# A change to a kernel

A Trainium2 kernel in Tile for eight cores. Each change is traced through the code before it is run; then its result is given, and at the end why.

## The inputs

From the reference program:

~~~python
D_MODEL = 1024
BATCH = 1
SEQ = 256
DEPTH = 2
CHUNK = 64
N_EVEN = (DEPTH + 1) // 2
N_ODD = DEPTH // 2
EPS = 1e-6
NEG_INF = -1e30
FOX_HEADS = 8
FOX_HEAD_DIM = 64
FOX_WIDTH = FOX_HEADS * FOX_HEAD_DIM
Q_BLOCK = 2 * CHUNK
POOL_WINDOWS = (2, 4, 8, 16)
POOL_GROUPS = 4
POOL_GROUP_DIM = 128
POOL_WIDTH = POOL_GROUPS * POOL_GROUP_DIM
EVEN_IN_WIDTH = 3 * FOX_WIDTH + FOX_HEADS + POOL_WIDTH
EVEN_MIX_WIDTH = FOX_WIDTH + POOL_WIDTH
SSM_WIDTH = D_MODEL
SSM_GROUP = 16
SSM_GROUPS = SSM_WIDTH // SSM_GROUP
SSM_STATE = 64
DT_MIN = 1e-3
DT_MAX = 1e-1
D_FF = 2816
N_EXPERTS = 8
TOP_K = 2
kernel_name = "hybrid_fox_pool_s5_moe_trunk"
~~~

The reference program's inputs, by name, type and shape, before any split over the cores:

~~~text
x: bfloat16 [1, 256, 1024]
even_mix_norm: bfloat16 [1, 1024]
even_w_in: bfloat16 [1, 1024, 2056]
even_b_forget: bfloat16 [1, 8]
even_w_pool: bfloat16 [1, 4, 128, 128]
even_pool_scale: bfloat16 [1, 512]
even_w_out: bfloat16 [1, 1024, 1024]
even_ffn_norm: bfloat16 [1, 1024]
even_ffn_w1: bfloat16 [1, 1024, 2816]
even_ffn_w3: bfloat16 [1, 1024, 2816]
even_ffn_w2: bfloat16 [1, 2816, 1024]
odd_mix_norm: bfloat16 [1, 1024]
odd_w_in: bfloat16 [1, 1024, 1024]
ssm_a_re: bfloat16 [1, 64, 64]
ssm_a_im: bfloat16 [1, 64, 64]
ssm_log_dt: bfloat16 [1, 64]
ssm_b_re: bfloat16 [1, 64, 64, 16]
ssm_b_im: bfloat16 [1, 64, 64, 16]
ssm_c_re: bfloat16 [1, 64, 16, 64]
ssm_c_im: bfloat16 [1, 64, 16, 64]
ssm_d: bfloat16 [1, 1024]
odd_w_glu_a: bfloat16 [1, 1024, 1024]
odd_w_glu_b: bfloat16 [1, 1024, 1024]
odd_moe_norm: bfloat16 [1, 1024]
router_w: bfloat16 [1, 1024, 8]
router_b: bfloat16 [1, 8]
expert_w1: bfloat16 [1, 8, 1024, 2816]
expert_w3: bfloat16 [1, 8, 1024, 2816]
expert_w2: bfloat16 [1, 8, 2816, 1024]
final_norm: bfloat16 [1024]
~~~

## The kernel

This version passes the check below. Parts that the changes do not touch are left out, as marked.

~~~python
import numpy as np
import ml_dtypes
import concourse.bass as bass
from concourse import mybir
AX = ("core_a", "core_b", "hbm")
def input_shard_spec():
    return {
        "even_w_out": (None, None, AX),
        "even_ffn_w1": (None, None, AX),
        "even_ffn_w3": (None, None, AX),
        "even_ffn_w2": (None, AX, None),
        "odd_w_in": (None, None, AX),
        "odd_w_glu_a": (None, None, AX),
        "odd_w_glu_b": (None, None, AX),
        "ssm_a_re": (None, AX, None),
        "ssm_a_im": (None, AX, None),
        "ssm_log_dt": (None, AX),
        "ssm_b_re": (None, AX, None, None),
        "ssm_b_im": (None, AX, None, None),
        "ssm_c_re": (None, AX, None, None),
        "ssm_c_im": (None, AX, None, None),
        "ssm_d": (None, AX),
        "router_w": (None, AX, None),
        "expert_w1": (None, None, None, AX),
        "expert_w3": (None, None, None, AX),
        "expert_w2": (None, None, AX, None),
    }
Q = 8
C = 256 // Q
NL = Q + 1 + C
def _nlist():
    n = np.concatenate([np.arange(Q + 1), Q * np.arange(C)]).astype(np.float32)
    return np.tile(n[None, :], (128, 1))
def _tables():
    i = np.arange(128)
    ident = (i[:, None] == i[None, :]).astype(np.float32)
    tri = np.concatenate([(i[:, None] <= i[None, :]).astype(np.float32), np.ones((128, 128), np.float32)], 1)
    mask = np.where(i[None, :] <= i[:, None], 0.0, -1e30).astype(np.float32)
    iota = np.tile(np.arange(1, 257, dtype=np.float32)[None, :], (128, 1))
    stri = (i[:, None] < i[None, :]).astype(np.float32)
    cb = np.concatenate([ident, tri, mask, iota, stri, _nlist()], 1).astype(ml_dtypes.bfloat16)
    t = np.arange(256)
    mw = np.zeros((4, 256, 256), np.float32)
    for g, w in enumerate((2, 4, 8, 16)):
        d = t[None, :] - t[:, None]
        mw[g] = np.where((d >= 0) & (d < w), 1.0 / np.minimum(t + 1, w)[None, :], 0.0) - (d == 0)
    return cb, mw.reshape(1024, 256).astype(np.float16)
WB = 12
DEPTH = 2.2
GATES = [30, 34, 57, 64, 83, 93]
def kernel(tc, ins, outs):
    nc = tc.nc
    bf, f32, hf = mybir.dt.bfloat16, mybir.dt.float32, mybir.dt.float16
    AF, ALU = mybir.ActivationFunctionType, mybir.AluOpType
    out = outs[0]
    V, A, T, G, SP = nc.vector, nc.scalar, nc.tensor, nc.gpsimd, nc.sync
    cbn, mwn = _tables()
    cb_d = nc.inline_tensor(cbn, name="cbt")
    mw_d = nc.inline_tensor(mwn, name="mwt")
    with tc.sbuf_pool(name="c", bufs=1) as cp, tc.psum_pool(name="ps", bufs=1) as pp, tc.manual_schedule():
        cnt = [0]
        def sb(shape, dt, name, tag=None, bufs=1):
            if tag is None:
                return cp.tile(shape, dt, name=name)
            return cp.tile(shape, dt, name=name, tag=tag, bufs=bufs)
        def bank(i, name, dt=f32):
            return pp.tile([128, 512 if dt == f32 else 1024], dt, name=name, offset=2048 * i)
        def ps4(name, i=0):
            return pp.tile([128, 4, 512], f32, name=name, offset=2048 * i)
        queue = []
        pend, held = [], []
        def load(dst, src, us):
            pend.append((dst, src, us))
        def flush(n, after=None):
            if after is not None:
                held[:] = [after]
            while pend and len(queue) < n:
                issue(*pend.pop(0))
        def issue(dst, src, us):
            ins_ = SP.dma_start(out=dst, in_=src)
            if held:
                tc.add_manual_dep(ins_.ins, held.pop().ins.name,
                                  mybir.DependencyInfo(mybir.DependencyClass.Sync, mybir.DependencyReason.DATA), reason="hold")
            acc = 0.0
            for j in range(len(queue) - 1, -1, -1):
                if acc >= DEPTH:
                    tc.add_manual_dep(ins_.ins, queue[j][0].ins.name,
                                      mybir.DependencyInfo(mybir.DependencyClass.Sync, mybir.DependencyReason.DATA), reason="pace")
                    break
                acc += queue[j][1]
            queue.append((ins_, us))
        xt = sb([128, 2, 1024], bf, "xt", "h4", 5)
        for a in range(2):
            issue(xt[:, a, :], ins["x"][0, 128 * a:128 * a + 128, :], 0.8)
        pid = SP.partition_id()
        ident_t = sb([128, 128], bf, "ident_t")
        A.dma_start(out=ident_t[:], in_=cb_d[:, 0:128])
        ident = ident_t[:]
        gv = sb([128, 128], bf, "gv")
        V.memset(gv[:], 0.0)
        A.dma_start(out=gv[0:8, :], in_=ins["even_mix_norm"][0].rearrange("(k p) -> k p", p=128))
        A.dma_start(out=gv[32:36, :], in_=ins["even_pool_scale"][0].rearrange("(k p) -> k p", p=128))
        cb = sb([128, 768 + NL], bf, "cb")
        tri = cb[:, 0:256]
# ... lines 105 to 109 left out
        wv = sb([128, 8, 129], bf, "wv")
        w_in = ins["even_w_in"][0].rearrange("(k p) c -> p k c", p=128)
        load(wv[:, :, 128:129], w_in[:, :, bass.ds(pid + 1536, 1)], 0.45)
        load(wq[:, :, 0:64], w_in[:, :, bass.ds(pid * 64, 64)], 0.73)
        load(wq[:, :, 64:128], w_in[:, :, bass.ds(pid * 64 + 512, 64)], 0.73)
        load(wv[:, :, 64:128], w_in[:, :, bass.ds(pid * 64 + 1544, 64)], 0.73)
        load(wv[:, :, 0:64], w_in[:, :, bass.ds(pid * 64 + 1024, 64)], 0.73)
        load(cb[:], cb_d[:, 128:896 + NL], 0.63)
        bfo = sb([128, 1], bf, "bfo")
        load(bfo[:], ins["even_b_forget"][:, bass.ds(pid, 1)].partition_broadcast(128), 0.1)
        wpl = sb([128, 4, 128], bf, "wpl", "k1", 6)
        load(wpl[:], ins["even_w_pool"][0].rearrange("g c d -> c g d"), 0.73)
        mw = sb([128, 2, 256], hf, "mw", "k1", 6)
        pid2 = SP.snap(pid // 2)
        load(mw[:], mw_d[bass.ds(pid2 * 256, 256), :].rearrange("(a p) s -> p a s", p=128), 0.4)
        wout = sb([128, 8, 128], bf, "wout")
        load(wout[0:64, :, :], ins["even_w_out"][0, 0:512, :].rearrange("(r p) f -> p r f", p=64), 0.73)
        wop = sb([128, 4, 128], bf, "wop", "k1", 6)
        load(wop[:], ins["even_w_out"][0, 512:1024, :].rearrange("(g p) f -> p g f", p=128), 0.73)
        xs = sb([128, 2, 128], bf, "xs")
        load(xs[:], ins["x"][0].rearrange("(a p) f -> p a f", p=128)[:, :, bass.ds(pid * 128, 128)], 0.37)
        gms = sb([128, 3], bf, "gms")
        for i, n in enumerate(["even_ffn_norm", "odd_mix_norm", "odd_moe_norm"]):
            load(gms[:, i:i + 1], ins[n][0].rearrange("(p o) -> p o", o=1)[bass.ds(pid * 128, 128), :], 0.06)
        def kp(ap):
            return ap.rearrange("(k p) f -> p k f", p=128)
        def load8(dst, src, us):
            for h in range(4):
                load(dst[:, 2 * h:2 * h + 2], kp(src)[:, 2 * h:2 * h + 2], us / 4)
        FT = [(0, 128), (128, 128), (256, 96)]
        def load_w2(dst, src, offs):
            for i, (o, m) in enumerate(offs):
                p0 = 128 - m if offs is FE else 0
                load(dst[p0:p0 + m, i, :], src[o:o + m, :], 0.8 * m / 128)
        FE = [(0, 128), (128, 128), (256, 96)]
        fw1 = sb([128, 8, 352], bf, "fw1", "w13", WB)
        load8(fw1, ins["even_ffn_w1"][0], 2.18)
        sc = sb([128, 3, 4], bf, "sc")
        for i, n in enumerate(["ssm_a_re", "ssm_a_im"]):
            load(sc[:, i, :], ins[n][0].rearrange("(t g) s -> (g s) t", g=2), 0.2)
        for g in range(2):
            load(sc[64 * g:64 * g + 64, 2, :],
                 ins["ssm_log_dt"][0].rearrange("(t g) -> g t", g=2)[g:g + 1, :].to_broadcast([64, 4]), 0.11)
        sB = sb([128, 2, 4, 16], bf, "sB")
        cn = sb([128, 2, 2, 64], bf, "cn")
        for i, n in enumerate(["re", "im"]):
            load(sB[:, i], ins["ssm_b_" + n][0].rearrange("(t g) s h -> (g s) t h", g=2), 0.2)
            load(cn[:, i], ins["ssm_c_" + n][0].rearrange("g h s -> (g h) s").unsqueeze(1).to_broadcast([128, 2, 64]), 0.18)
        dD = sb([128, 1], bf, "dD")
        load(dD[:], ins["ssm_d"][0].rearrange("(p o) -> p o", o=1), 0.06)
        fw3 = sb([128, 8, 352], bf, "fw3", "w13", WB)
        load8(fw3, ins["even_ffn_w3"][0], 2.18)
        fw2 = sb([128, 3, 1024], bf, "fw2", "w2", 6)
        load_w2(fw2, ins["even_ffn_w2"][0], FT)
        wodd = sb([128, 8, 128], bf, "wodd", "k2", 5)
        load8(wodd, ins["odd_w_in"][0], 1.46)
        wga = sb([128, 8, 128], bf, "wga", "k2", 5)
        wgb = sb([128, 8, 128], bf, "wgb", "k2", 5)
        load8(wgb, ins["odd_w_glu_b"][0], 1.46)
        load8(wga, ins["odd_w_glu_a"][0], 1.46)
        rwb = sb([128, 8], bf, "rwb")
        load(rwb[:], ins["router_w"][0], 0.06)
        rbb = sb([128, 8], bf, "rbb")
        load(rbb[:], ins["router_b"][0:1, :].to_broadcast([128, 8]), 0.06)
        gfb = sb([128, 128], bf, "gfb")
        load(gfb[:], ins["final_norm"].rearrange("(o f) -> o f", o=1)[:, bass.ds(pid * 128, 128)].to_broadcast([128, 128]), 0.2)
        ew = []
        for e in range(8):
            e1 = sb([128, 8, 352], bf, "e1_%d" % e, "w13", WB)
            load8(e1, ins["expert_w1"][0, e], 2.18)
            e3 = sb([128, 8, 352], bf, "e3_%d" % e, "w13", WB)
            load8(e3, ins["expert_w3"][0, e], 2.18)
            e2 = sb([128, 3, 1024], bf, "e2_%d" % e, "w2", 6)
            load_w2(e2, ins["expert_w2"][0, e], [(0, 128), (128, 128), (224, 128)])
            ew.append((e1, e3, e2))
        onesb = sb([128, 128], bf, "onesb")
        identf = sb([128, 128], f32, "identf")
        identh = sb([128, 128], hf, "identh")
        nhalf = sb([128, 2], f32, "nhalf")
        ck = sb([1, 4], mybir.dt.int32, "ck")
        ones8 = sb([128, 8], f32, "ones8")
        zb = sb([128, 1], bf, "zb")
        xst = sb([128, 4, 2, C + 1], hf, "xst")
        ca0 = sb([128, 1, 2, 4, 2, 16], hf, "ca0")
        mb = sb([128, Q, 2, 4, 2, 16], hf, "mb", "h4", 5)
        zm = sb([128, 1], f32, "zm")
        mixr = sb([128, 8, 256], hf, "mixr")
        x1r = sb([128, 8, 256], hf, "x1r")
        s1r = sb([128, 8, 2], f32, "s1r")
        s2r = sb([128, 8, 2], f32, "s2r")
        y_ = sb([128, 8, 768], hf, "y_")
        fr = sb([128, 8, 256], hf, "fr")
        x3rf = sb([128, 8, 146], f32, "x3rf")
        hA = sb([128, 2, 3, 128], hf, "hA")
        hV = sb([128, 2, 5, 128], hf, "hV", "h4", 5)
        ca = sb([128, Q, 2, 4, 2, 16], hf, "ca", "h4", 5)
        kb = sb([128, Q, 128], hf, "kb", "k2", 5)
        gT = sb([128, 36], f32, "gT")
        bff = sb([128, 1], f32, "bff")
        gmf = sb([128, 3], f32, "gmf")
        zf = sb([128, 2], f32, "zf")
        az = sb([128, 2], f32, "az")
# ... lines 212 to 218 left out
        PT = sb([128, 2, 256], hf, "PT", "k1", 6)
        mixs = sb([128, 256], hf, "mixs")
        wpT = sb([128, 4, 128], hf, "wpT", "k1", 6)
        x1b = sb([128, 256], hf, "x1b")
        x1f = sb([128, 256], f32, "x1f")
        scf = sb([128, 3, 4], f32, "scf")
        dt_ = sb([128, 4], f32, "dt_")
        ad = sb([128, 2, 4], f32, "ad")
        mg = sb([128, 4, Q + 1], f32, "mg")
        yflat = y_[:].rearrange("p a b -> p (a b)")
        ph = yflat[:, 4752:5408].bitcast(f32).rearrange("p (a t n) -> p a t n", a=2, t=4)
        rd = yflat[:, 4096:4752].bitcast(f32).rearrange("p (a t n) -> p a t n", a=2, t=4)
        cs = sb([128, 2, 4, NL], f32, "cs")
        ap_ = sb([128, 2, 4, Q + 1], f32, "ap_")
        mq = sb([128, 4, 2, C], f32, "mq")
        cf = sb([128, 8, 4], f32, "cf")
        bb = sb([128, 2, 4, 16], f32, "bb")
        tm = sb([128, 2, 4, 16], f32, "tm")
        ct = sb([128, 2, 4, 16], f32, "ct")
        ctn = sb([128, 2, 4, 16], f32, "ctn")
        wouth = wout[:].bitcast(hf)
        x2r = mixr
        gr = x1r
        finr = x3rf[:].rearrange("p r c -> p (r c)")[:, 0:1040].rearrange("p (r c) -> p r c", r=8)
        x3r = x3rf[:].bitcast(hf)[:, :, 0:256].rearrange("p r (a c) -> p r a c", a=2)
        flush(GATES[0])
        V.memset(onesb[:], 1.0)
        V.memset(nhalf[:], -0.5)
        for i, v in enumerate((1, 2, 256)):
            V.memset(ck[0:1, i:i + 1], v)
        V.memset(ones8[:], 1.0)
        V.memset(zb[:], 0.0)
        A.preload_act_table_set("natural_log_exp_and_others")
        G.memset(xst[:], 0.0)
        G.memset(ca0[:], 0.0)
        G.memset(mb[:], 0.0)
        G.memset(zm[:], 1.0)
        G.memset(zm[0:32], 0.0)
        def creg(eng, i, v):
            return nc.values_load(ck[0:1, i:i + 1], engines=(eng.engine,), skip_runtime_bounds_check_because="constant")
        one = {"T": creg(T, 0, 1), "A": creg(A, 0, 1)}
        c2 = creg(A, 1, 2)
        c256 = creg(A, 2, 256)
        def rstd_from_ss(ss, name, n=2, eps=False):
            if eps:
                ms = sb([128, n], f32, name + "m")
                V.tensor_scalar(ms[:], ss, 1e-6, None, ALU.add)
                ss = ms[:]
            r = sb([128, n], f32, name)
            G.tensor_tensor(r[:], ss, nhalf[:, 0:n], ALU.pow)
            return r
        def row_bcast(r, name, bk):
            p = bank(bk, name + "p")
            for a in range(2):
                T.matmul(p[:, 128 * a:128 * a + 128], lhsT=r[:, a:a + 1].to_broadcast([128, 128]), rhs=identf[:],
                         start=True, stop=True)
            o = sb([128, 256], f32, name)
            A.copy(o[:], p[:, 0:256])
            return o
        def warm(bk, n, cols=512):
            w = bank(bk, "warm") if isinstance(bk, int) else bk
            for _ in range(n):
                T.matmul(w[:, 0:cols], lhsT=onesb[:], rhs=zb[:].to_broadcast([128, cols]), start=True, stop=True)
        shared = [mixr[:], x1r[:], s1r[:], fr[:], s2r[:], x3rf[:]]
        with tc.collective(replica_groups=[list(range(8))], shared_outs=shared, sems=13) as cc:
            sem = cc.sems
            warm(3, 7)
            G.tensor_copy(identh[:], ident)
            G.tensor_copy(identf[:], ident)
            G.memset(ca[:], 0.0)
            G.memset(kb[:], 0.0)
            tps = []
            ss = sb([128, 3], f32, "ss")
            flat = y_[:].rearrange("p a b -> p (a b)")
            V.tensor_tensor_reduce(out=flat[:, 0:1024], in0=xt[:, 0, :], in1=xt[:, 0, :], scale=1.0 / 1024, scalar=1e-6, op0=ALU.mult, op1=ALU.add,
                                   accum_out=ss[:, 0:1])
            gtp = bank(2, "gtp", bf)
            for a in range(2):
                tp = bank(a, "xtp%d" % a, bf)
                for k in range(8):
                    T.transpose(tp[:, 128 * k:128 * k + 128], xt[:, a, 128 * k:128 * k + 128], ident)
                    if a == 0 and k == 3:
                        T.transpose(gtp[:, 0:128], gv[:], ident)
                tps.append(tp)
            A.copy(gT[:], gtp[:, 0:36])
            for a in range(2):
                for k in range(3):
                    A.activation(hA[:, a, k], tps[a][:, 128 * k:128 * k + 128], AF.Copy, scale=gT[:, k:k + 1])
                V.tensor_tensor(hV[:, a], tps[a][:, 384:1024].rearrange("p (k t) -> p k t", k=5),
                                gT[:, 3:8].unsqueeze(2).to_broadcast([128, 5, 128]), ALU.mult)
            A.activation(flat[:, 1024:1536], xt[:, 1, 0:512], AF.Square, scale=1.0 / 32, accum_out=ss[:, 1:2])
            V.tensor_tensor_reduce(out=flat[:, 1536:2048], in0=xt[:, 1, 512:1024], in1=xt[:, 1, 512:1024], scale=1.0 / 1024, scalar=1e-6,
                                   op0=ALU.mult, op1=ALU.add, accum_out=ss[:, 2:3])
            V.tensor_tensor(ss[:, 1:2], ss[:, 1:2], ss[:, 2:3], ALU.add)
            rs = rstd_from_ss(ss[:, 0:2], "rs0")
            V.tensor_copy(bff[:], bfo[:])
            G.tensor_copy(wouth[0:64], wout[0:64])
            def hk(k):
                return hA[:, :, k, :] if k < 3 else hV[:, :, k - 3, :]
            qk = bank(4, "qk")
            for k in range(8):
                T.matmul(qk[:, 0:256], lhsT=wq[:, k, :], rhs=hk(k), start=k == 0, stop=k == 7)
            fgp = bank(2, "fgp")
            for a in range(2):
                for k in range(8):
                    T.matmul(fgp[:, a:a + 1], lhsT=hk(k)[:, a], rhs=wv[:, k, 128:129], start=k == 0, stop=k == 7)
            vp = bank(5, "vp")
            for a in range(2):
                for k in range(8):
                    T.matmul(vp[:, 256 * a:256 * a + 128], lhsT=hk(k)[:, a], rhs=wv[:, k, 0:128], start=k == 0, stop=k == 7)
            rp_ = bank(3, "rsBp")
            for a in range(2):
                T.matmul(rp_[:, 128 * a:128 * a + 128], lhsT=rs[:, a:a + 1].to_broadcast([128, 128]), rhs=identf[:], start=True, stop=True)
            wt = bank(0, "wt", bf)
            for g in range(4):
                T.transpose(wt[:, 128 * g:128 * g + 128], wpl[:, g, :], ident)
            for a in range(2):
                V.scalar_tensor_tensor(zf[:, a:a + 1], fgp[:, a:a + 1], rs[:, a:a + 1], bff[:], ALU.mult, ALU.add)
            V.scalar_tensor_tensor(az[:], zf[:], -1.0, zf[:], ALU.mult, ALU.max)
            A.activation(ez[:], az[:], AF.Exp, scale=-1.0)
# ... lines 339 to 350 left out
            for a in (1, 0):
                n = 128 * (a + 1)
                S = Sps[a] = bank(6 + a, "S%d" % a)
# ... lines 354 to 362 left out
            for a in (1, 0):
                n = 128 * (a + 1)
                S = Sps[a]
# ... lines 366 to 383 left out
            for h in range(2):
                wf = bank(4 + h, "wf%d" % h)
                wfs.append(wf)
                for i in range(4):
                    r = 4 * h + i
# ... lines 389 to 398 left out
            T.matmul(mix[0:64, 128:256], lhsT=vs[:, 1, 0:64], rhs=PT[:, 1, 128:256], start=False, stop=True)
            flush(GATES[1], V.tensor_copy(mixs[:], mix[:, 0:256]))
            V.tensor_copy(gmf[:], gms[:])
            A.copy(wouth[64:128, 0:4, :].rearrange("p r f -> p (r f)"), wfs[0][64:128, :])
            V.tensor_copy(wouth[64:128, 4:8, :].rearrange("p r f -> p (r f)"), wfs[1][64:128, :])
            inc = cc.remote_dma_broadcast_einops(mixr[:], mixs[:], remote_sem=sem[0], repeat="R p f -> S p R f")
            t12 = yflat[:, 2048:3072].rearrange("p (a b) -> p a b", a=2)
            t34 = yflat[:, 3072:4096].rearrange("p (a b) -> p a b", a=2)
# ... lines 407 to 409 left out
            dg = sb([128, 128], bf, "dg")
            x2f = sb([128, 256], f32, "x2f")
            x2b = x1b
            u = sb([128, Q, C], hf, "u")
            p1 = sb([128, 4, 2, C], f32, "p1", "k1", 6)
# ... lines 415 to 435 left out
            def coef3():
                def bc(a):
                    return a.unsqueeze(2).to_broadcast([128, 4, 16])
                V.tensor_tensor(tm[:, 0], sB[:, 0], bc(cf[:, 4]), ALU.mult)
                V.tensor_tensor(tm[:, 1], sB[:, 1], bc(cf[:, 5]), ALU.mult)
                V.tensor_tensor(bb[:, 0], tm[:, 0], tm[:, 1], ALU.subtract)
                V.tensor_tensor(tm[:, 0], sB[:, 1], bc(cf[:, 4]), ALU.mult)
                V.tensor_tensor(tm[:, 1], sB[:, 0], bc(cf[:, 5]), ALU.mult)
                V.tensor_tensor(bb[:, 1], tm[:, 0], tm[:, 1], ALU.add)
            def cmul(E, dst, v, vn, tt, p0, n, only=None):
                t1 = tt[:, 0, 0:64 * n].rearrange("p (j t h) -> p j t h", t=4, h=16)
                t2 = tt[:, 1, 0:64 * n].rearrange("p (j t h) -> p j t h", t=4, h=16)
                for o in range(2):
                    if only is not None and o != only:
                        continue
                    pr = ap_[:, 0].rearrange("p t j -> p j t")[:, p0:p0 + n].unsqueeze(3).to_broadcast([128, n, 4, 16])
                    pi = ap_[:, 1].rearrange("p t j -> p j t")[:, p0:p0 + n].unsqueeze(3).to_broadcast([128, n, 4, 16])
                    w = vn if o else v
                    vr = w[:, 0].unsqueeze(1).to_broadcast([128, n, 4, 16])
                    vi = w[:, 1].unsqueeze(1).to_broadcast([128, n, 4, 16])
                    E.tensor_tensor(t1, pr, vi if o else vr, ALU.mult)
                    E.tensor_tensor(t2, pi, vr if o else vi, ALU.mult)
                    for g in range(2):
                        s = slice(64 * g, 64 * g + 64)
                        E.tensor_tensor(dst[s, 0:n, o, :, g, :], t1[s], t2[s], ALU.add if o else ALU.subtract)
            def ctrans():
                tp = bank(2, "ctp", bf)
                for i in range(2):
                    T.transpose(tp[:, 128 * i:128 * i + 128], cn[:, i].rearrange("p g s -> p (g s)"), ident)
                tv = tp[:, 0:256].rearrange("p (i t g h) -> p i t g h", i=2, g=2, h=16)
                for i in range(2):
                    for g in range(2):
                        A.copy(ct[64 * g:64 * g + 64, i], tv[64 * g:64 * g + 64, i, :, g, :])
                V.tensor_scalar(ctn[:], ct[:], -1.0, None, ALU.mult)
            V.tensor_copy(scf[:], sc[:])
            A.activation(dt_[:], scf[:, 2, :], AF.Exp)
            V.tensor_tensor(ad[:, 0], scf[:, 0], dt_[:], ALU.mult)
            V.scalar_tensor_tensor(ad[:, 1], scf[:, 1], float(1.0 / (2 * np.pi)), dt_[:], ALU.mult, ALU.mult)
            V.tensor_tensor(mg[:], nlt[:, 0:Q + 1].unsqueeze(1).to_broadcast([128, 4, Q + 1]),
                            ad[:, 0].unsqueeze(2).to_broadcast([128, 4, Q + 1]), ALU.mult)
            V.tensor_tensor(ph[:, 1], nlt.unsqueeze(1).to_broadcast([128, 4, NL]), ad[:, 1].unsqueeze(2).to_broadcast([128, 4, NL]), ALU.mult)
            A.activation(mg[:], mg[:], AF.Exp)
            A.preload_act_table_set("silu_and_others")
            V.tensor_scalar(ph[:, 0], ph[:, 1], 0.25, None, ALU.add)
            V.tensor_scalar(rd[:], ph[:], 12582912.0, None, ALU.add)
            V.tensor_scalar(rd[:], rd[:], -12582912.0, None, ALU.add)
            V.tensor_tensor(rd[:], ph[:], rd[:], ALU.subtract)
            A.activation(cs[:], rd[:], AF.Sin, scale=6.2831845)
            warm(0, 7)
            x1p = bank(6, "x1p")
            for a in range(2):
                T.matmul(x1p[:, 128 * a:128 * a + 128], lhsT=xs[:, a, :], rhs=ident, start=a == 0, stop=False)
            cc.wait_inc(sem[0], inc, acquire=[mixr[:]])
            for r in range(8):
                T.matmul(x1p[:, 0:256], lhsT=wouth[:, r, :], rhs=mixr[:, r, :], start=False, stop=r == 7)
            flush(GATES[2], V.tensor_scalar(x1b[:], x1p[:, 0:256], gmf[:, 0:1], None, ALU.mult))
            inc = cc.remote_dma_broadcast_einops(x1r[:], x1b[:], remote_sem=sem[1], repeat="R p f -> S p R f")
            def sumsq_send(src, dst, sm_, name, bk):
                sq = sb([128, 256], bf, name + "q")
                A.activation(sq[:], src, AF.Square, scale=1.0 / 32)
                p = bank(bk, name + "p")
                for a in range(2):
                    T.matmul(p[:, a:a + 1], lhsT=sq[:, 128 * a:128 * a + 128], rhs=onesb[:, 0:1], start=True, stop=True)
                s = sb([128, 2], f32, name + "s")
                V.tensor_scalar(s[:], p[:, 0:2], 1e-6 / 8, None, ALU.add)
                return cc.remote_dma_broadcast_einops(dst[:], s[:], remote_sem=sm_, repeat="R p f -> S p R f")
            inc2 = sumsq_send(x1p[:, 0:256], s1r, sem[2], "q1", 7)
            A.copy(x1f[:], x1p[:, 0:256])
            ctrans()
            dn = [bank(3 + i, "dn%d" % i) for i in range(4)]
            for i in range(4):
                T.matmul(dn[i][:], lhsT=onesb[:], rhs=zb[:].to_broadcast([128, 512]), start=True, stop=False)
            warm(0, 6)
            coef2()
            cc.wait_inc(sem[2], inc2, acquire=[s1r[:]])
            def rstd_recv(srcv, name):
                t = sb([128, 2], f32, name + "t")
                V.tensor_reduce(t[:], srcv[:].rearrange("p r a -> p a r"), mybir.AxisListType.X, ALU.add)
                return rstd_from_ss(t[:], name)
            r1 = rstd_recv(s1r, "r1")
            cmul(G, ca, ct, ctn, t34, 1, Q)
            coef3()
            cmul(V, ca0, ct, ctn, t12, 0, 1)
            cc.wait_inc(sem[1], inc, acquire=[x1r[:]])
            ab = [bank(i, "ab%d" % i) for i in range(3)]
            fs = [sb([128, 256], hf, "fs%d" % i, "mst", 6) for i in range(3)]
            def up(i, h):
                o, m = FT[i]
                for k in range(8):
                    T.matmul(ab[i][0:m, 256 * h:256 * h + 256], lhsT=(fw1, fw3)[h][:, k, o:o + m], rhs=x1r[:, k, :], start=k == 0, stop=k == 7)
            def glu(i):
                m = FT[i][1]
                a_ = sb([128, 256], f32, "fa", "k1", 6)
                b_ = sb([128, 256], f32, "fb", "k1", 6)
                V.tensor_tensor(a_[0:m], ab[i][0:m, 0:256], r1B[0:m], ALU.mult)
                A.activation(a_[0:m], a_[0:m], AF.Silu)
                V.tensor_tensor(b_[0:m], ab[i][0:m, 256:512], r1B[0:m], ALU.mult)
                V.tensor_tensor(fs[i][0:m], a_[0:m], b_[0:m], ALU.mult)
            def down(i):
                o, m = FT[i]
                for f in range(8):
                    T.matmul(dn[f // 2][:, 256 * (f % 2):256 * (f % 2) + 256], lhsT=fw2[0:m, i, 128 * f:128 * f + 128], rhs=fs[i][0:m],
                             start=False, stop=i == 2 and f % 2 == 1)
            up(0, 0)
            up(0, 1)
            r1B = row_bcast(r1, "r1B", 7)
            up(1, 0)
            up(1, 1)
            glu(0)
            glu(1)
            up(2, 0)
            up(2, 1)
            down(0)
            down(1)
            glu(2)
            down(2)
            for i in range(4):
                o = fpart[:, 2 * i:2 * i + 2, :].rearrange("p m t -> p (m t)")
                if i % 2:
                    last = V.tensor_copy(o, dn[i][:])
                else:
                    A.copy(o, dn[i][:])
            flush(GATES[3], last)
            inc = cc.remote_dma_broadcast_einops(fr[:], fpart[:], remote_sem=sem[3], rearrange="R p S f -> S p R f")
            cmul(V, mb, bb, bb, t12, 0, Q, only=0)
            V.tensor_copy(dDf[:], dD[:])
            V.tensor_scalar(dg[:], ident, dDf[:], None, ALU.mult)
            V.memset(mq[:], 0.0)
            V.tensor_copy(mq[:, :, :, 1:C], mg[:, :, Q:Q + 1].unsqueeze(2).to_broadcast([128, 4, 2, C - 1]))
            def mtrans(i):
                for h in range(2):
                    tp = bank(h, "mtp", hf)
                    for q in range(4):
                        T.transpose(tp[:, 128 * q:128 * q + 128], mb[:, Q - 1 - 4 * h - q, i].rearrange("p t g h -> p (t g h)"), identh[:])
                    A.copy(mt[:, 4 * h:4 * h + 4, i], tp[:, 0:512].rearrange("p (q s) -> p q s", q=4))
            mtrans(0)
            cc.wait_inc(sem[3], inc, acquire=[fr[:]])
            x2p = bank(7, "x2p")
            for r in range(8):
                T.matmul(x2p[:, 0:256], lhsT=ident, rhs=fr[:, r, :], start=r == 0, stop=r == 7)
            V.tensor_tensor(x2f[:], x2p[:, 0:256], x1f[:], ALU.add)
            flush(GATES[4], V.tensor_scalar(x2b[:], x2f[:], gmf[:, 1:2], None, ALU.mult))
            inc = cc.remote_dma_broadcast_einops(x2r[:], x2b[:], remote_sem=sem[6], repeat="R p f -> S p R f")
            inc2 = sumsq_send(x2f[:], s2r, sem[7], "q2", 3)
            cmul(V, mb, bb, bb, t12, 0, Q, only=1)
            warm(2, 4)
            mtrans(1)
            kps = bank(4, "kps")
            for q in range(Q):
                for i in range(2):
                    for t in range(4):
                        T.matmul(kps[32 * t:32 * t + 32, 32 * q:32 * q + 32], lhsT=mb[:, q, i, t].rearrange("p g h -> p (g h)"),
                                 rhs=ca0[:, 0, i, t].rearrange("p g h -> p (g h)"), start=i == 0, stop=i == 1,
                                 tile_position=(0, 32 * t))
            cc.wait_inc(sem[7], inc2, acquire=[s2r[:]])
            r2 = rstd_recv(s2r, "r2")
            for t in range(4):
                o = kb[32 * t:32 * t + 32, :, 32 * t:32 * t + 32]
                i_ = kps[32 * t:32 * t + 32, 0:32 * Q].rearrange("p (q c) -> p q c", q=Q)
                A.copy(o, i_)
            warm(2, 3)
            cc.wait_inc(sem[6], inc, acquire=[x2r[:]])
            up_ = bank(7, "up")
            for k in range(8):
                T.matmul(up_[:, 0:256], lhsT=wodd[:, k, :], rhs=x2r[:, k, :], start=k == 0, stop=k == 7)
            r2B = row_bcast(r2, "r2B", 6)
# ... lines 602 to 612 left out
            for q in range(Q):
                T.matmul(yp[:, C * q:256], lhsT=kb[:, q, :], rhs=u[:, 0:Q - q, :].rearrange("p j c -> p (j c)"), start=False, stop=False)
            warm(7, 4)
            cosc = cs[:, 0, :, Q + 1:NL]
            sinc = cs[:, 1, :, Q + 1:NL]
# ... lines 618 to 629 left out
            for q in range(Q):
                for i in range(2):
                    for t in range(4):
                        T.matmul(yp[32 * t:32 * t + 32, C * q:C * q + C], lhsT=ca[:, q, i, t].rearrange("p g h -> p (g h)"),
                                 rhs=xst[:, t, i, 0:C], start=False, stop=q == Q - 1 and i == 1, tile_position=(0, 32 * t))
            last = A.activation(g_[:].rearrange("p (c j) -> p j c", j=Q), yp[:, 0:256].rearrange("p (j c) -> p j c", j=Q), AF.Gelu_apprx_tanh)
            flush(GATES[5], last)
            inc = cc.remote_dma_broadcast_einops(gr[:], g_[:], remote_sem=sem[8], repeat="R p f -> S p R f")
            rw = sb([128, 8], f32, "rw")
            rbf = sb([128, 8], f32, "rbf")
# ... lines 640 to 666 left out
            for i in range(4):
                V.memset(yb[i][:], 0.0)
            V.tensor_scalar(rw[:], rwb[:], gmf[:, 2:3], None, ALU.mult)
            V.tensor_copy(rbf[:], rbb[:])
            warm(7, 9)
            cc.wait_inc(sem[8], inc, acquire=[gr[:]])
            gp = bank(6, "gp")
            for k in range(8):
# ... lines 675 to 678 left out
            V.scalar_tensor_tensor(sg[:], sg[:], 1.0, gp[:, 0:256], ALU.add, ALU.mult)
            V.scalar_tensor_tensor(x3f[:], sg[:], 0.5, x2f[:], ALU.mult, ALU.add)
            x3s = sb([128, 256], bf, "x3s", "mst", 6)
            A.activation(x3s[:], x3f[:], AF.Square, scale=1.0 / 32)
            V.tensor_scalar(x3g[:], x3f[:], gmf[:, 2:3], None, ALU.mult)
            x3t = bank(7, "x3t")
            lgp = bank(5, "lgp")
# ... lines 686 to 695 left out
            V.tensor_scalar(pay[:, 144:146], lgp[:, 16:18], 1e-6 / 8, None, ALU.add)
            flush(1000, A.copy(pay[:].bitcast(hf)[:, 0:256], x3gt[:, 0:256]))
            inc = cc.remote_dma_broadcast_einops(x3rf[:], pay[:], remote_sem=sem[9], repeat="R p f -> S p R f")
            A.copy(x3o[:].rearrange("p a f -> p (a f)"), x3t[:, 0:256])
            A.preload_act_table_set("silu_and_others")
            G.iota(io5[:], pattern=[[1, 512]], base=0, channel_multiplier=0, allow_small_or_imprecise_dtypes=True)
            mab = [bank(4 + i, "mab%d" % i) for i in range(4)]
            for i in range(4):
                V.memset(mab[i][:], 0.0)
            warm(mab[2], 10)
            cc.wait_inc(sem[9], inc, acquire=[x3rf[:]])
            V.tensor_reduce(lgs[:], x3rf[:, :, 128:146].rearrange("p r c -> p c r"), mybir.AxisListType.X, ALU.add)
            r3 = rstd_from_ss(lgs[:, 16:18], "r3")
# ... lines 709 to 717 left out
            for c, m in ((0, ((onesb, 0), (onesb, 1))), (8, ((stri, 0),)), (16, ((onesb, 0), (stri, 1)))):
                m = [(l, a, k) for l, a in m for k in range(2)]
                for n_, (l, a, k) in enumerate(m):
                    T.matmul(rp[:, c:c + 8], lhsT=l[:, 0:128], rhs=oh[:, a, k], start=n_ == 0, stop=n_ == len(m) - 1)
            warm(mab[2], 2)
            V.tensor_scalar(ci[0:1, 0:8], rp[0:1, 0:8], 1.0, None, ALU.max)
            V.scalar_tensor_tensor(pm[:].rearrange("p a e -> p (a e)"), rp[:, 8:24], 1.0, Mb[:].rearrange("p a e -> p (a e)"), ALU.add, ALU.mult)
            Ss = {}
            def sel(e):
                Ss[e] = sb([128, 2, 256], bf, "S", "S", 4)
                for a in range(2):
                    (G if e > 2 else V).tensor_scalar(Ss[e][:, a, :], iota1, pm[:, a, e:e + 1], r3[:, a:a + 1], ALU.is_equal, ALU.mult)
# ... lines 730 to 739 left out
            def reg(eng, idx, lo, hi):
                return nc.values_load(ci[0:1, idx:idx + 1], engines=(eng.engine,), min_val=lo, max_val=hi,
                                      skip_runtime_bounds_check_because="counts and offsets of 512 routed slots")
            unit = [0]
            def ab_bank():
                unit[0] += 1
                return (mab[0:3] + yb + mab[3:4])[unit[0] % 8]
            def prep(e):
                n = reg(T, e, 1, 256)
                shp["T", e] = T.shape_register(e)
                T.move_shape([shp["T", e]], [[(one["T"], n), (one["T"], one["T"]), (one["T"], one["T"]), (one["T"], one["T"])]])
                n = reg(A, e, 1, 256)
                shp["A", e] = A.shape_register(e)
                A.move_shape([shp["A", e]], [[(one["A"], n), (c256, c2), (one["A"], one["A"]), (one["A"], one["A"])]])
            def gather(e):
                for h in range(4):
                    gath(e, h)
            def gath(e, h):
                gb = ab_bank()
                gpv = gb[:].rearrange("p (k s) -> p k s", s=256)
                for k in range(2):
                    for a in range(2):
                        T.matmul(gpv[:, k, :].shape_from_register(shp["T", e]), lhsT=x3r[:, 2 * h + k, a, 0:128],
                                 rhs=Ss[e][:, a, :].shape_from_register(shp["T", e]), start=a == 0, stop=a == 1)
                A.activation(hs[e][:, 2 * h:2 * h + 2, :].shape_from_register(shp["A", e]), gpv.shape_from_register(shp["A", e]), AF.Copy)
            ms_ = {}
            def up_proj(e, inter=(), at=()):
                for i, o in enumerate((0, 128, 224)):
                    ab = ab_bank()
                    for h in range(2):
                        for k in range(8):
                            T.matmul(ab[:, 256 * h:256 * h + 256].shape_from_register(shp["T", e]), lhsT=ew[e][h][:, k, o:o + 128],
                                     rhs=hs[e][:, k, :].shape_from_register(shp["T", e]), start=k == 0, stop=k == 7)
                    sl_ = sb([128, 256], bf, "msl", "msl", 3)
                    A.activation(sl_[:], ab[:, 0:256], AF.Silu)
                    st = sb([128, 256], bf, "mst", "mst", 6)
                    if i == 2:
                        V.scalar_tensor_tensor(st[:], ab[:, 256:512], zm[:], sl_[:], ALU.mult, ALU.mult)
                    else:
                        V.tensor_tensor(st[:], ab[:, 256:512], sl_[:], ALU.mult)
                    ms_[e, i] = st
                    for k, f in enumerate(inter):
                        if at[k] == i:
                            gath(f, k)
            dst_ = {}
            def prep_y(e):
                lo = 256 if e == 7 else 0
                ra = reg(A, 8 + e, lo, 512)
                rv = reg(V, 8 + e, lo, 512)
                rg = None
                dst_[e] = (lo, ra, rv, rg)
            def down_proj(e):
                yt = [ab_bank() for i in range(4)]
                for m in range(8):
                    for i in range(3):
                        T.matmul(yt[m // 2][:, 256 * (m % 2):256 * (m % 2) + 256].shape_from_register(shp["T", e]), lhsT=ew[e][2][:, i, 128 * m:128 * m + 128],
                                 rhs=ms_[e, i][:].shape_from_register(shp["T", e]), start=i == 0, stop=i == 2)
                lo, ra, rv, rg = dst_[e]
                for i in range(4):
                    src = yt[i][:].rearrange("p (m s) -> p m s", m=2)
                    who = ("AVAA" if 4 < e < 7 else "AVAV")[i]
                    r_ = {"A": ra, "V": rv, "G": rg}[who]
                    d = y_[:, 2 * i:2 * i + 2, lo:768][:, :, bass.ds(r_ - lo, 256)]
                    if who == "A":
                        A.copy(d, src)
                    else:
                        (V if who == "V" else G).tensor_copy(d, src)
            prep(0)
            prep(1)
            gather(0)
            V.tensor_tensor(dm[:], mx[:, :, 0], mx[:, :, 1], ALU.subtract)
            A.activation(gts[:], dm[:].unsqueeze(2).to_broadcast([128, 2, 2]), AF.Tanh, scale=0.5)
            V.tensor_scalar(gts[:, :, 0], gts[:, :, 0], 1.0, 0.5, ALU.add, ALU.mult)
            V.tensor_scalar(gts[:, :, 1], gts[:, :, 1], -0.5, 0.5, ALU.mult, ALU.add)
            V.tensor_tensor(ohf[:], oh[:], so[:].unsqueeze(2).to_broadcast([128, 2, 2, 8]), ALU.mult)
            V.tensor_reduce(sl[:], ohf[:], mybir.AxisListType.X, ALU.add)
            prep(2)
            up_proj(0, [1] * 4, (0, 0, 1, 2))
            def scatter_matrix(a):
                G.tensor_scalar(sgt[:, 0], io5[:], sl[:, a, 0:1], gts[:, a, 0:1], ALU.is_equal, ALU.mult)
                G.tensor_scalar(sgt[:, 1], io5[:], sl[:, a, 1:2], gts[:, a, 1:2], ALU.is_equal, ALU.mult)
                G.tensor_tensor(sgw[:, a], sgt[:, 0], sgt[:, 1], ALU.add)
            for e in range(3, 8):
                sel(e)
            for a in range(2):
                scatter_matrix(a)
            for e in range(8):
                if e < 5:
                    prep(e + 3)
                prep_y(e)
                if e < 7:
                    up_proj(e + 1, [e + 2] * 4 if e < 6 else (), (0, 0, 1, 2))
                down_proj(e)
                if e == 6:
                    incA = cc.remote_dma_broadcast_einops(mixr[:], y_[:, :, 0:256], remote_sem=sem[10], rearrange="R p S f -> S p R f")
            incB = cc.remote_dma_broadcast_einops(x1r[:], y_[:, :, 256:512], remote_sem=sem[11], rearrange="R p S f -> S p R f")
            ysl = sb([128, 4, 128], hf, "ysl")
            fo = sb([128, 2, 128], f32, "fo", "k1", 6)
            payf = sb([128, 130], f32, "payf")
            ss4 = sb([128, 2], f32, "ss4")
            ob = sb([128, 2, 8, 128], bf, "ob", "h4", 5)
            stp = yb[1][:].bitcast(hf)
            for q in range(4):
                for a in range(2):
                    T.transpose(stp[:, 256 * q + 128 * a:256 * q + 128 * a + 128], sgw[:, a, 128 * q:128 * q + 128], identh[:])
            V.tensor_copy(sgT[:].rearrange("p q t -> p (q t)"), stp)
            warm(mab[1], 4)
            cb2 = [mab[1], yb[2]]
            fin = [mab[2], yb[0]]
            for h in range(2):
                src = (mixr, x1r)[h]
                cc.wait_inc(sem[10 + h], (incA, incB)[h], acquire=[src[:]])
                for q in range(2):
                    for r in range(8):
                        T.matmul(cb2[h][:, 128 * q:128 * q + 128], lhsT=src[:, r, 128 * q:128 * q + 128], rhs=ident, start=r == 0, stop=r == 7)
                A.copy(ysl[:, 2 * h:2 * h + 2, :].rearrange("p q f -> p (q f)"), cb2[h][:, 0:256])
            for a in range(2):
# ... lines 857 to 861 left out
            for a in range(2):
                V.tensor_tensor_reduce(out=sqt[:, a], in0=fo[:, a], in1=fo[:, a], scale=1.0 / 1024,
                                       scalar=1e-6 / 8, op0=ALU.mult, op1=ALU.add, accum_out=payf[:, 128 + a:129 + a])
            inc = cc.remote_dma_broadcast_einops(finr, payf[:], remote_sem=sem[12], repeat="R p f -> S p R f")
            cc.wait_inc(sem[12], inc, acquire=[finr])
            V.tensor_reduce(ss4[:], finr[:, :, 128:130].rearrange("p r a -> p a r"), mybir.AxisListType.X, ALU.add)
            r4 = rstd_from_ss(ss4[:], "r4")
# ... lines 869 to 876 left out
~~~

## The check

Each version is built for the chip and then run in the instruction-level simulator with its race detector on. The run must end, and the outputs must be finite and agree with the reference within bounds. A version can fail by a data race, a semaphore race, a deadlock, NaN or inf, wrong values, a read of memory that it has not written, or a refusal by the build. The simulator fills memory that was never written with NaN and refuses most reads of bytes that still belong to an earlier tile. Tile gives a tile its slot at its first write; tiles of one tag take their slots in the order in which the code first writes them, while other ready work may be reordered; a deadlock over slots is found when the kernel is built. The race detector takes semaphore waits and drains, with what follows from them, as order. Queue order serves between TensorE's matmuls and transposes, except in the row-tile case below; on another engine it does not order a compute instruction's write after an earlier compute instruction's read, whatever the distance. It also counts as data races, when nothing orders them, two engines on one PSUM bank and 32-partition quadrant, reads included; two matmuls from different row tiles of one tiling mode into one bank and quadrant; and two Pool instructions in which different Q7 cores both read or both write the same 16 partitions, the cores being counted from each operand's start partition. A wait on an engine's compute instruction covers its earlier compute instructions. Most reads of SBUF or PSUM bytes last written under another tensor's name are refused, padding included.

## Change 1, to the kernel above

~~~diff
--- before.py
+++ after.py
@@ -47,7 +47,7 @@
     return cb, mw.reshape(1024, 256).astype(np.float16)
 WB = 12
 DEPTH = 2.2
-GATES = [30, 34, 57, 64, 83, 93]
+GATES = [26, 31, 56, 61, 81, 91]
 def kernel(tc, ins, outs):
     nc = tc.nc
     bf, f32, hf = mybir.dt.bfloat16, mybir.dt.float32, mybir.dt.float16
@@ -129,13 +129,15 @@
         xs = sb([128, 2, 128], bf, "xs")
         load(xs[:], ins["x"][0].rearrange("(a p) f -> p a f", p=128)[:, :, bass.ds(pid * 128, 128)], 0.37)
         gms = sb([128, 3], bf, "gms")
+        pidg = G.partition_id()
         for i, n in enumerate(["even_ffn_norm", "odd_mix_norm", "odd_moe_norm"]):
-            load(gms[:, i:i + 1], ins[n][0].rearrange("(p o) -> p o", o=1)[bass.ds(pid * 128, 128), :], 0.06)
+            G.dma_start(out=gms[:, i:i + 1], in_=ins[n][0].rearrange("(p o) -> p o", o=1)[bass.ds(pidg * 128, 128), :])
         def kp(ap):
             return ap.rearrange("(k p) f -> p k f", p=128)
-        def load8(dst, src, us):
-            for h in range(4):
-                load(dst[:, 2 * h:2 * h + 2], kp(src)[:, 2 * h:2 * h + 2], us / 4)
+        def load8(dst, src, us, n=4):
+            m = 8 // n
+            for h in range(n):
+                load(dst[:, m * h:m * h + m], kp(src)[:, m * h:m * h + m], us / n)
         FT = [(0, 128), (128, 128), (256, 96)]
         def load_w2(dst, src, offs):
             for i, (o, m) in enumerate(offs):
@@ -143,7 +145,7 @@
                 load(dst[p0:p0 + m, i, :], src[o:o + m, :], 0.8 * m / 128)
         FE = [(0, 128), (128, 128), (256, 96)]
         fw1 = sb([128, 8, 352], bf, "fw1", "w13", WB)
-        load8(fw1, ins["even_ffn_w1"][0], 2.18)
+        load8(fw1, ins["even_ffn_w1"][0], 2.18, 2)
         sc = sb([128, 3, 4], bf, "sc")
         for i, n in enumerate(["ssm_a_re", "ssm_a_im"]):
             load(sc[:, i, :], ins[n][0].rearrange("(t g) s -> (g s) t", g=2), 0.2)
@@ -156,7 +158,7 @@
             load(sB[:, i], ins["ssm_b_" + n][0].rearrange("(t g) s h -> (g s) t h", g=2), 0.2)
             load(cn[:, i], ins["ssm_c_" + n][0].rearrange("g h s -> (g h) s").unsqueeze(1).to_broadcast([128, 2, 64]), 0.18)
         dD = sb([128, 1], bf, "dD")
-        load(dD[:], ins["ssm_d"][0].rearrange("(p o) -> p o", o=1), 0.06)
+        G.dma_start(out=dD[:], in_=ins["ssm_d"][0].rearrange("(p o) -> p o", o=1))
         fw3 = sb([128, 8, 352], bf, "fw3", "w13", WB)
         load8(fw3, ins["even_ffn_w3"][0], 2.18)
         fw2 = sb([128, 3, 1024], bf, "fw2", "w2", 6)
@@ -180,7 +182,7 @@
             e3 = sb([128, 8, 352], bf, "e3_%d" % e, "w13", WB)
             load8(e3, ins["expert_w3"][0, e], 2.18)
             e2 = sb([128, 3, 1024], bf, "e2_%d" % e, "w2", 6)
-            load_w2(e2, ins["expert_w2"][0, e], [(0, 128), (128, 128), (224, 128)])
+            load_w2(e2, ins["expert_w2"][0, e], FE)
             ew.append((e1, e3, e2))
         onesb = sb([128, 128], bf, "onesb")
         identf = sb([128, 128], f32, "identf")
@@ -241,6 +243,8 @@
         gr = x1r
         finr = x3rf[:].rearrange("p r c -> p (r c)")[:, 0:1040].rearrange("p (r c) -> p r c", r=8)
         x3r = x3rf[:].bitcast(hf)[:, :, 0:256].rearrange("p r (a c) -> p r a c", a=2)
+        for e in range(5):
+            G.memset(ew[e][2][0:32, 2, :], 0.0)
         flush(GATES[0])
         V.memset(onesb[:], 1.0)
         V.memset(nhalf[:], -0.5)
@@ -282,11 +286,9 @@
         shared = [mixr[:], x1r[:], s1r[:], fr[:], s2r[:], x3rf[:]]
         with tc.collective(replica_groups=[list(range(8))], shared_outs=shared, sems=13) as cc:
             sem = cc.sems
-            warm(3, 7)
+            warm(3, 5)
             G.tensor_copy(identh[:], ident)
             G.tensor_copy(identf[:], ident)
-            G.memset(ca[:], 0.0)
-            G.memset(kb[:], 0.0)
             tps = []
             ss = sb([128, 3], f32, "ss")
             flat = y_[:].rearrange("p a b -> p (a b)")
@@ -313,6 +315,8 @@
             rs = rstd_from_ss(ss[:, 0:2], "rs0")
             V.tensor_copy(bff[:], bfo[:])
             G.tensor_copy(wouth[0:64], wout[0:64])
+            G.memset(ca[:], 0.0)
+            G.memset(kb[:], 0.0)
             def hk(k):
                 return hA[:, :, k, :] if k < 3 else hV[:, :, k - 3, :]
             qk = bank(4, "qk")
@@ -488,18 +492,18 @@
             cc.wait_inc(sem[0], inc, acquire=[mixr[:]])
             for r in range(8):
                 T.matmul(x1p[:, 0:256], lhsT=wouth[:, r, :], rhs=mixr[:, r, :], start=False, stop=r == 7)
-            flush(GATES[2], V.tensor_scalar(x1b[:], x1p[:, 0:256], gmf[:, 0:1], None, ALU.mult))
+            V.tensor_scalar(x1b[:], x1p[:, 0:256], gmf[:, 0:1], None, ALU.mult)
             inc = cc.remote_dma_broadcast_einops(x1r[:], x1b[:], remote_sem=sem[1], repeat="R p f -> S p R f")
-            def sumsq_send(src, dst, sm_, name, bk):
+            def sumsq_send(src, dst, sm_, name, bk, gate):
                 sq = sb([128, 256], bf, name + "q")
                 A.activation(sq[:], src, AF.Square, scale=1.0 / 32)
                 p = bank(bk, name + "p")
                 for a in range(2):
                     T.matmul(p[:, a:a + 1], lhsT=sq[:, 128 * a:128 * a + 128], rhs=onesb[:, 0:1], start=True, stop=True)
                 s = sb([128, 2], f32, name + "s")
-                V.tensor_scalar(s[:], p[:, 0:2], 1e-6 / 8, None, ALU.add)
+                flush(gate, V.tensor_scalar(s[:], p[:, 0:2], 1e-6 / 8, None, ALU.add))
                 return cc.remote_dma_broadcast_einops(dst[:], s[:], remote_sem=sm_, repeat="R p f -> S p R f")
-            inc2 = sumsq_send(x1p[:, 0:256], s1r, sem[2], "q1", 7)
+            inc2 = sumsq_send(x1p[:, 0:256], s1r, sem[2], "q1", 7, GATES[2])
             A.copy(x1f[:], x1p[:, 0:256])
             ctrans()
             dn = [bank(3 + i, "dn%d" % i) for i in range(4)]
@@ -557,6 +561,7 @@
                     A.copy(o, dn[i][:])
             flush(GATES[3], last)
             inc = cc.remote_dma_broadcast_einops(fr[:], fpart[:], remote_sem=sem[3], rearrange="R p S f -> S p R f")
+            G.memset(ew[5][2][0:32, 2, :], 0.0)
             cmul(V, mb, bb, bb, t12, 0, Q, only=0)
             V.tensor_copy(dDf[:], dD[:])
             V.tensor_scalar(dg[:], ident, dDf[:], None, ALU.mult)
@@ -574,9 +579,9 @@
             for r in range(8):
                 T.matmul(x2p[:, 0:256], lhsT=ident, rhs=fr[:, r, :], start=r == 0, stop=r == 7)
             V.tensor_tensor(x2f[:], x2p[:, 0:256], x1f[:], ALU.add)
-            flush(GATES[4], V.tensor_scalar(x2b[:], x2f[:], gmf[:, 1:2], None, ALU.mult))
+            V.tensor_scalar(x2b[:], x2f[:], gmf[:, 1:2], None, ALU.mult)
             inc = cc.remote_dma_broadcast_einops(x2r[:], x2b[:], remote_sem=sem[6], repeat="R p f -> S p R f")
-            inc2 = sumsq_send(x2f[:], s2r, sem[7], "q2", 3)
+            inc2 = sumsq_send(x2f[:], s2r, sem[7], "q2", 3, GATES[4])
             cmul(V, mb, bb, bb, t12, 0, Q, only=1)
             warm(2, 4)
             mtrans(1)
@@ -830,6 +835,8 @@
                 if e < 7:
                     up_proj(e + 1, [e + 2] * 4 if e < 6 else (), (0, 0, 1, 2))
                 down_proj(e)
+                if e < 2:
+                    G.memset(ew[6 + e][2][0:32, 2, :], 0.0)
                 if e == 6:
                     incA = cc.remote_dma_broadcast_einops(mixr[:], y_[:, :, 0:256], remote_sem=sem[10], rearrange="R p S f -> S p R f")
             incB = cc.remote_dma_broadcast_einops(x1r[:], y_[:, :, 256:512], remote_sem=sem[11], rearrange="R p S f -> S p R f")
~~~

### Trace

**Step 1. Hunks.**
- GATES becomes `[26, 31, 56, 61, 81, 91]`, the queue lengths at which each `flush` stops.
- `gms` gets three DMAs from the Pool queue, indexed by a new `pidg`. `load8` takes a piece count `n`.
- `fw1` is loaded in two pieces, and `dD` is loaded from Pool.
- `e2` is loaded with `FE`, so chunk 2 is source rows 256:352 into partitions 32:128.
- Pool memsets clear `ew[e][2][0:32, 2, :]`: e = 0..4 before the first flush, e = 5 after gate 3, and e = 6, 7 after `down_proj(0)` and `down_proj(1)`. The pool tag is `w2`, 6 slots.
- `warm(3, 5)` replaces `warm(3, 7)`.
- The memsets of `ca` (tag `h4`) and `kb` (tag `k2`) move after the `wouth[0:64]` copy.
- `sumsq_send` gets a `gate` and flushes behind its `s` write. The flushes behind `x1b` and `x2b` go.

**Step 2. Does every load still get issued before its reader in the code?**
Old count: 2 for `xt`, 12 from `wv` to `xs` makes 14, `gms` 17, `fw1` 21, `sc` 25, `sB`/`cn` 29, `dD` 30. That equals the old first gate, so the left-out lines 105 to 109 hold no load.
New count: 14, `fw1` 16, `sc` 20, `sB`/`cn` 24, `fw3` 28, `fw2` 31, `wodd` 35, `wgb` 39, `wga` 43, `rwb`/`rbb`/`gfb` 46, `e1_0` 50, `e3_0` 54, `e2_0` 57, `e1_1` 61, `e3_1` 65, `e2_1` 68, expert 2 ends at 79, `e1_3` 83, `e3_3` 87, `e2_3` 90.
Gate 26 covers all through `cn` and two pieces of `fw3`. Gate 31 covers `fw3` and `fw2`, before `up` and `down`. Gate 56 covers `wodd`, `wga`, `wgb`, `rwb`, `rbb` and `gfb`, before their use. `flush(1000, ...)` issues the rest before `gather(0)`. No reader precedes its load.

**Step 3. Does `load8` with n = 2 cover `fw1`?**
m = 4: h = 0 writes 0:4 and h = 1 writes 4:8, with `kp(src)` cut alike. With n = 4, m = 2, as before. Complete.

**Step 4. Are the Pool DMAs legal and seen by their readers?**
`pidg = G.partition_id()` gives Pool its own register, so the offset `pidg * 128` does not borrow SP's `pid`. They are plain copies, bf16 to bf16, without transpose, and the Trainium skill's DMA page ties only transposes to the other queues, so software descriptors may carry them. `gms` is read by `V.tensor_copy(gmf[:], gms[:])` and `dD` by `V.tensor_copy(dDf[:], dD[:])`. Both stand later in the code, and Tile puts the completion wait on each.

**Step 5. Is the new `e2` layout right numerically?**
`load_w2` tests `offs is FE`; `FE` is bound before its first call, and the expert calls pass that same object. Trip i = 0: p0 = 0, rows 0:128. i = 1: p0 = 0, rows 128:256. i = 2: m = 96, p0 = 32, `dst[32:128, 2, :]` from `src[256:352]`.
`up_proj` uses o = 224 for i = 2, so partition p holds hidden unit 224 + p. Partition 32 is unit 256 and 127 is 351, which matches. Partitions 0:32 repeat units 224:256, and `st` there is multiplied by `zm`, which is 0. With weights cleared the product is 0 times 0. `fw2` passes `FT`, a different object, and reads only `0:m`, so it stays at p0 = 0. Values are unchanged.

**Step 6. Are partitions 0:32 of chunk 2 written before `down_proj` reads all 128?**
`lhsT=ew[e][2][:, i, ...]` reads them. For e = 0..4 the memset is ahead of everything; e = 5 is cleared after gate 3; e = 6 and 7 in trips 0 and 1 of the loop, five or six trips before `down_proj(6)` and `down_proj(7)`. All eight experts are covered, under their own names, so NaN from unwritten memory has no entry here.

**Step 7. Do the `w2` slots deadlock?**
First writes in code order: `e2_0` to `e2_4` by memset (five slots), `fw2` by its loads at counts 29 to 31 (the sixth), then `e2_5`.
The memset of `e2_5` precedes its loads in the code, since gate 3 stops at 61. It needs a free slot. `fw2` was last read in `down(2)`, already behind in the code, and the other five tiles are live. Slots come from a free pool, so it takes `fw2`'s. `down(2)` needs `fs[2]` and `dn`, neither of which waits on this memset, so no cycle.
`e2_6` and `e2_7` are first written by SP loads in `flush(1000, ...)`. They wait for `e2_0` and `e2_1`, released by `down_proj(0)` and `down_proj(1)`. The SP order before `e2_6` needs `fw1`, `fw3`, `e1_0` and `e3_0` free, all read by `up` and `up_proj(0)`. Their weights are loaded earlier in the queue.
The Pool memset of `e2_6` stands after `down_proj(0)`; what Pool must deliver to experts 0 and 1, `sel(3..7)` and `scatter_matrix`, is already ahead of it. Nothing in trips 0 and 1 waits on a Pool instruction behind it. The build finds no cycle on the printed lines.

**Step 8. Can the memset of `e2_6` race?**
Its bytes are partitions 0:32 of chunk 2; the SP loads write chunks 0 and 1, and partitions 32:128 of chunk 2. These are disjoint. The old owner's readers are TensorE matmuls of `down_proj(0)`; the new tile's slot depends on that release, and Tile generates the wait. The later reader on TensorE gets a dependency on the Pool write. The Pool memsets start at partition 0, so cores 0 and 1 own 0:32, the same cores that any start-0 Pool access uses there.

**Step 9. Moved `ca` and `kb` memsets.**
`ca` is next written by `cmul(G, ca, ...)`, and `kb` by `A.copy(o, i_)` onto diagonal blocks; both come much later. In `h4`, first writes become `xt`, `mb`, `hV`, `ca`: four of five slots, with `ob` last among the visible tiles. In `k2`, `kb` still comes before `wodd`, which waits for gate 2. Neither order closes a loop. `rs0` on Pool now runs ahead of these memsets, and no operand is shared.

**Step 10. Moved flushes.**
Both visible calls pass the new argument: `GATES[2]` and `GATES[4]`. The held instruction is the `s` write, which depends on `p`, `sq` and `x1p` or `x2f`. Those need no load beyond gate 31 in the first case, or 61 in the second, so the first held DMA waits on something that finishes. 31→56 and 61→81 both pop at least one load, so `held` is consumed. The waits on `sem[1]`, `sem[2]`, `sem[6]` and `sem[7]` keep their increments in place.

**Step 11. `warm(3, 5)`.**
Two fewer dummy matmuls in bank 3; no reader takes that data. Nothing else follows.

**Step 12. Weighing.**
No fault has been found. The riskiest new access is the Pool memset of `e2_6` and `e2_7` into slots that SP also fills. The lines `down_proj(e)` / `if e < 2:` close it, standing after the old tile's last read and well before `down_proj(6)`. Remaining doubt lies in slot allocation for `e2_5` and in the left-out lines. The forecast is that the run ends with the right values.

Verdict before the run: it passes the check (chance of passing: 86 in 100).

### Result

The version passed the check.

## Why change 1 passed

A near version deadlocked:

~~~text
concourse.bass_interp.DeadlockException: Deadlock detected!
Tile e2_5_159 (needed by I-583, InstMemset from kernel.py::523) is waiting for a slot of tag 'w2' of pool 'c' (bufs=6); all of that tag's slots are held by e2_0_144, e2_1_147, e2_2_150, e2_3_153, e2_4_156, fw2_135.
If the tiles on a line above must be live at the same time, raise bufs= for their tag or give some of them another tag.
Core 0, ins I-598, InstRemoteWaitInc from kernel.py::526 deadlocked waiting for instruction I-583, InstMemset from kernel.py::523 to start in instruction I-598
[cut]
~~~

From that version to this one:

~~~diff
--- before.py
+++ after.py
@@ -140,10 +140,7 @@
                 load(dst[:, m * h:m * h + m], kp(src)[:, m * h:m * h + m], us / n)
         FT = [(0, 128), (128, 128), (256, 96)]
-        zero2 = []
         def load_w2(dst, src, offs):
             for i, (o, m) in enumerate(offs):
                 p0 = 128 - m if offs is FE else 0
-                if p0:
-                    zero2.append(dst)
                 load(dst[p0:p0 + m, i, :], src[o:o + m, :], 0.8 * m / 128)
         FE = [(0, 128), (128, 128), (256, 96)]
@@ -247,4 +244,6 @@
         finr = x3rf[:].rearrange("p r c -> p (r c)")[:, 0:1040].rearrange("p (r c) -> p r c", r=8)
         x3r = x3rf[:].bitcast(hf)[:, :, 0:256].rearrange("p r (a c) -> p r a c", a=2)
+        for e in range(5):
+            G.memset(ew[e][2][0:32, 2, :], 0.0)
         flush(GATES[0])
         V.memset(onesb[:], 1.0)
@@ -520,6 +519,4 @@
             r1 = rstd_recv(s1r, "r1")
             cmul(G, ca, ct, ctn, t34, 1, Q)
-            for e in range(6):
-                G.memset(zero2[e][0:32, 2, :], 0.0)
             coef3()
             cmul(V, ca0, ct, ctn, t12, 0, 1)
@@ -565,4 +562,5 @@
             flush(GATES[3], last)
             inc = cc.remote_dma_broadcast_einops(fr[:], fpart[:], remote_sem=sem[3], rearrange="R p S f -> S p R f")
+            G.memset(ew[5][2][0:32, 2, :], 0.0)
             cmul(V, mb, bb, bb, t12, 0, Q, only=0)
             V.tensor_copy(dDf[:], dD[:])
@@ -839,5 +837,5 @@
                 down_proj(e)
                 if e < 2:
-                    G.memset(zero2[6 + e][0:32, 2, :], 0.0)
+                    G.memset(ew[6 + e][2][0:32, 2, :], 0.0)
                 if e == 6:
                     incA = cc.remote_dma_broadcast_einops(mixr[:], y_[:, :, 0:256], remote_sem=sem[10], rearrange="R p S f -> S p R f")
~~~

The easiest place to break was the sixth expert clear, which needs a slot of tag `w2` with `bufs=6`. The other holders are `e2_0` to `e2_4`, all live until their `down_proj`, and `fw2`. So `e2_5` can only take the slot of `fw2`, whose last reader is `down(2)`.

The passing version writes `G.memset(ew[5][2][0:32, 2, :], 0.0)` after `flush(GATES[3], last)`, behind `down(2)` and behind `cc.wait_inc(sem[1], inc, acquire=[x1r[:]])`.

The near version cleared six tiles in `for e in range(6)`, right after `cmul(G, ca, ct, ctn, t34, 1, Q)` and before that wait. Its message says I-583, an InstMemset, waits for a `w2` slot, and lists exactly those six holders, `fw2_135` included. I-598, an InstRemoteWaitInc, waits for I-583 to start. The message puts I-598 at line 526, and by the hunk header `-520,6`, which puts the memset at 523, that line is the `sem[1]` wait; `up` reads `x1r` behind it, and `down` needs what `up` feeds. `fw2` could then never be freed. I-598 stands behind the memset by the written order that `tc.manual_schedule()` fixes at the build; at run time `cc.wait_inc` by default only declares a count that the later accesses of `x1r` wait for, and holds no engine.

The deciding rule, slots given at first write and a tag's tiles first written in code order, comes from the check's text; the message shows two links of the cycle, and the code gives the third, from `fw2` through `down(2)` back to the wait. Chip behaviour: not run.

The trace in hindsight. Step 7 decided it: it found five live slots and gave `e2_5` the slot of `fw2`, because `down(2)` is "already behind in the code". It did not mention the `sem[1]` wait that closed the near version's cycle.

Step 6 is false twice. "five or six trips before": the clear of `e2_6` is in trip 0 and its reader in trip 6, that of `e2_7` in trip 1 and its reader in trip 7, so six trips both times. "ahead of everything": the `xt` DMAs and `V.memset(gv[:], 0.0)` stand earlier; the true place is before the first flush.

Step 12 called `e2_6` and `e2_7` riskiest; the near run points to `e2_5`, which it kept as a doubt. The pass settles that doubt at the build. It does not show that lines 105 to 109 hold no load: Step 2 infers that only from a count that equals the old first gate, and a gate need not fall there. Step 7 also files `sel(3..7)` and `scatter_matrix` under Pool's work for experts 0 and 1; they feed experts 3 to 7 and the final combine, and they do stand ahead of the clear.

To carry over. When a new early write touches a tile of a full tag, count the live tiles and check that the last reader of the slot it must take, with the waits that reader needs, stands before the write in the code, or at least waits neither on the write nor, directly or through others, on an instruction held behind it.
